# A change to a kernel

A Trainium2 kernel in raw Bass. Each change is traced through the code before it is run; then its result is given, and at the end why.

## The inputs

From the reference program:

~~~python
D_MODEL = 1024
BATCH = 1
SEQ = 1024
DEPTH = 1
M_HEADS = 4
M_V_DIM = 128
M_QK_DIM = 64
M_CHUNK = 64
A_HEADS = 8
A_HEAD_DIM = 64
WINDOWS = (128, 512, 2048)
DILATIONS = (1, 4, 16)
ROT_DIM = A_HEAD_DIM // 4
ROPE_THETA = 500000.0
MIX_WIDTH = M_HEADS * M_V_DIM + A_HEADS * A_HEAD_DIM
IN_SPLITS = (M_HEADS * M_QK_DIM, M_HEADS * M_QK_DIM, M_HEADS * M_V_DIM, M_HEADS * M_V_DIM,
             4 * M_HEADS, A_HEADS * A_HEAD_DIM, A_HEADS * A_HEAD_DIM, A_HEADS * A_HEAD_DIM)
IN_COLS = sum(IN_SPLITS)
D_FF = 2816
N_MOD = 9
HALF_STEP = 0.5
EPS = 1e-6
NEG_INF = -1e30
DEPTH_2 = 2
HEAD_DIM = 64
ATTN_W = D_MODEL // 2
N_Q_HEADS = ATTN_W // HEAD_DIM
N_KV_HEADS = N_Q_HEADS // 4
GQA_GROUP = N_Q_HEADS // N_KV_HEADS
KV_W = N_KV_HEADS * HEAD_DIM
CONV_W = D_MODEL // 4
CONV_HEADS = CONV_W // HEAD_DIM
CONV_K = 3
FFT_W = D_MODEL // 4
FFT_GROUP_DIM = 64
FFT_GROUPS = FFT_W // FFT_GROUP_DIM
MIX_W = ATTN_W + CONV_W + FFT_W
IN_W = sum(IN_SIZES)
GRID_W = 64
def setup_inputs(seed=0):
    out = dict(first_inputs(seed))
    for name, value in second_inputs(seed + 1).items():
        if name != "x":
            out[name + "_2"] = value
    return out
def setup_inputs(seed=0):
    import zlib
    import numpy as np
    out = dict(_drawn_inputs(seed))
    spreads = {}
    factors = {'g_ffn1': 8.0,
     'g_mix': 7.952,
     'g_q': 8.0,
     'g_k': 8.0,
     'g_mh': 51.436,
     'g_ffn2': 8.0,
     'g_final': 2.763,
     'b_ada_2': 8.0,
     'q_gain_2': 8.0,
     'k_gain_2': 8.0,
     'ln_b_2': 3.898}
    for name, (base, spread) in spreads.items():
        noise = np.random.default_rng([zlib.crc32(name.encode()), seed]).standard_normal(out[name].shape)
        drawn = base * np.exp(spread * noise) if base else spread * noise
        out[name] = __import__('jax').numpy.asarray(drawn.astype(out[name].dtype))
    for name, factor in factors.items():
        out[name] = (out[name] * factor).astype(out[name].dtype)
    return out
~~~

## The kernel

This version passes the check below. Parts that the changes do not touch are left out, as marked.

~~~python
from contextlib import ExitStack
import numpy as np
import concourse.bass as bass
from concourse import mybir
F32 = mybir.dt.float32
F32R = mybir.dt.float32r
ALU = mybir.AluOpType
ACT = mybir.ActivationFunctionType
AX = mybir.AxisListType
P = 128
S = 1024
D = 1024
KT = D // P
ST = S // P
HALF = 512
# ... lines 16 to 25 left out
RAW = 2
EARLY = 8
BLK = 2048
M_HEADS, M_QK, M_V = 4, 64, 128
A_HEADS, A_DIM = 8, 64
# ... lines 31 to 58 left out
    def mark(self, *event):
        self.count += self.step
        self.value[event] = self.count
        self.latest[self.owner] = (self.sem, self.count)
        return self.sem, self.step
    def at(self, *event):
        if self.dry:
            return self.sem, self.value.get(event, 1)
        return self.sem, self.value[event]
    def now(self):
        return self.sem, self.count
class Idle:
    def then_inc(self, sem, n):
        return self
    def wait_ge(self, sem, n):
        return self
# ... lines 75 to 83 left out
        self.half = [psum[:, 2 * i + h, :] for h in range(2)]
# ... lines 85 to 87 left out
        self.of, self.place = {}, {}
# ... lines 89 to 96 left out
        for before, which in waits:
# ... lines 98 to 108 left out
        self.of[key], self.place[key] = self.pairs[i], i
# ... lines 110 to 117 left out
        self.of[key] = self.pairs[b // 2].half[b % 2]
# ... lines 119 to 125 left out
        self.of[key] = self.pairs[b // 2].half[b % 2]
# ... lines 127 to 136 left out
        self.plan, self.entry, self.chunk_end = plan, entry, chunk_end
        self.index = {tag: n for n, (_, _, _, tag) in enumerate(plan)}
        self.at, self.due = 0, []
# ... lines 140 to 146 left out
        for part in range(parts_of(tag)):
# ... lines 148 to 184 left out
class Counter:
    def __init__(self):
        self.n = 0
    def next(self):
        self.n += 1
        return self.n - 1
# ... lines 191 to 229 left out
def make_plan(ins):
    plan = []
# ... lines 232 to 266 left out
        for i, (heads, half) in enumerate(OUT2_BLOCKS):
            plan.append(("w", columns(ins["w_out_2"][l][4 * heads:4 * heads + 4], half, HALF), (4, HALF), ("out2", l, i)))
    return plan
def memory(nc, ctx):
    t = Box()
    def sb(name, shape, dt, scope):
        return scope.enter_context(nc.sbuf_tensor(name, shape, dt))
# ... lines 274 to 287 left out
    t.one = sb("one", [P, 1], F32, ctx)
    t.eps = sb("eps", [P, 3], F32, ctx)
    t.sq = sb("sq", [P, S], F32, ctx)
    t.sqh = [t.sq[:, h * HALF:(h + 1) * HALF] for h in range(2)]
    t.raw = rings("w_raw", RAW, [P, BLK], F32, ctx)
    t.hi = sb("w_hi", [P, 2 * BLK], F32R, ctx)
    t.lo = sb("w_lo", [P, 2 * BLK], F32R, ctx)
# ... lines 295 to 389 left out
    def attention_tiles(name, scope, between=None):
# ... lines 391 to 413 left out
        a.th = rings(f"{name}_th", 2, [P, ST, 256], F32R, scope)
        a.tl = rings(f"{name}_tl", 2, [P, ST, 256], F32R, scope)
# ... lines 416 to 422 stand in the diff
    def mix_tiles(m, name, scope):
# ... lines 424 to 426 left out
    m = t.mix1 = Box()
    with ExitStack() as ma:
        m.mixa = split("mix1a", [P, 4, S], ma)
        with ExitStack() as sc:
            m.at = attention_tiles("attn1", sc)
        mix_tiles(m, "mix1", ma)
# ... lines 433 to 488 left out
def scratch(nc):
# ... lines 490 to 497 left out
    d.mix = nc.dram_tensor("mix_scratch", [KT, P, S], F32).ap()
# ... lines 499 to 503 left out
def program_of(nc, ctx, ins, out):
    t, d = memory(nc, ctx), scratch(nc)
    ps = Pairs(t.psum)
    plan = make_plan(ins)
    latest, point, signals = {}, {}, []
    def signal(name, owner, step=1):
        signals.append(Signal(ctx.enter_context(nc.semaphore(name)), owner, step, latest))
        return signals[-1]
    def loaded(name, owner, n):
        return [signal(f"{name}{i}", owner, 16) for i in range(n)]
# ... lines 514 to 517 left out
    tile_done, ada_turned, sum_done = (signal(n, "PE") for n in ("tile_done", "ada_turned", "sum_done"))
# ... lines 519 to 523 left out
    cs_done, w_hi, squared, guessed = (signal(n, "ACT") for n in ("cs_done", "w_hi", "squared", "guessed"))
    h_hi, gate_silu, a_hi, rope_act = (signal(n, "ACT") for n in ("h_hi", "gate_silu", "a_hi", "rope_act"))
    out_hi, staged, exped, num_hi = (signal(n, "ACT") for n in ("out_hi", "staged", "exped", "num_hi"))
    half_res, mix_hi, copied = (signal(n, "ACT") for n in ("half_res", "mix_hi", "copied"))
    ml_act, conv_act, four_act = (signal(n, "ACT") for n in ("ml_act", "conv_act", "four_act"))
    ln_squares, ln_z, ln_h, ln_hi, x_tok = (signal(n, "ACT") for n in ("ln_squares", "ln_z", "ln_h", "ln_hi", "x_tok"))
    ready, w_done, mod = (signal(n, "DVE") for n in ("ready", "w_done", "mod"))
    norm, scaled, h_lo, gated, a_lo = (signal(n, "DVE") for n in ("norm", "scaled", "h_lo", "gated", "a_lo"))
    x_new, summed, rope_dve, out_lo = (signal(n, "DVE") for n in ("x_new", "summed", "rope_dve", "out_lo"))
    maxed, num_lo, recip, res_done = (signal(n, "DVE") for n in ("maxed", "num_lo", "recip", "res_done"))
    last_scaled, added, t_sums = (signal(n, "DVE") for n in ("last_scaled", "added", "t_sums"))
# ... lines 535 to 540 stand in the diff
    ml_qk, ml_v = loaded("ml_qk_in", "SP", 4), loaded("ml_v_in", "SP", 2)
    ml_stored3 = signal("ml_last_stored", "SP", 16)
    u_in, g_in, alt_in = loaded("fo_u_in", "POOL", 2), signal("fo_g_in", "POOL", 16), signal("fo_alternating_in", "POOL", 16)
    out_stored = signal("out_stored", "SP", 16)
    row_in, gain_stored = signal("row_in", "POOL", 16), signal("gain_stored", "POOL", 16)
    table_in, gates_in, rows_stored = (signal(n, "POOL", 16) for n in ("table_in", "gates_in", "rows_stored"))
    hi_stored, lo_stored = loaded("hi_stored", "POOL", 2), loaded("lo_stored", "POOL", 2)
# ... lines 548 to 553 left out
    cols, sqh = t.cols, t.sqh
# ... lines 555 to 569 left out
    def raw_of(n):
        size = int(np.prod(plan[n][2]))
        return (t.early[n] if n < EARLY else t.raw[n % RAW])[:, 0:size]
    def landed(n):
        return (early_in[n] if n < EARLY else w_in[n % RAW]).at(n)
    place, part_before, turn, small, first, order_ = {}, {}, 0, 0, 0, []
    for n, (kind, _, shape, tag) in enumerate(plan):
        for part in range(parts_of(tag) if kind == "w" else 0):
# ... lines 578 to 580 left out
            if parts_of(tag) == 1:
                if tag[0] == "gu" and tag[2] == 0:
                    first = turn
# ... lines 584 to 596 left out
    t.mix1.at.mask = t.raw[first_out1 % RAW][:, 0:1920]
# ... lines 598 to 604 left out
    def gated_weights(n):
        tag = plan[n][3]
        return tag[0] == "out2" and OUT2_BLOCKS[tag[2]][1] == 1
    def part_split(n, part):
        tag = plan[n][3]
        if gated_weights(n):
            return tuple(v[:] for v in t.b2[tag[1]].w[tag[2] - 2])
# ... lines 612 to 617 stand in the diff
        return v.rearrange("p (f c) -> p f c", f=2) if len(src.shape) == 3 else v
    def sum_tile(m, j, k):
        return (m.kept[0][k], m.kept[1][NS + k], m.kept[1][k], m.kept[1][NS + k])[j][:]
    def tile_of(m, k, h):
        if m.kept is None:
# ... lines 623 to 638 left out
    def tensor_program(e):
        blocks = Blocks(plan, lambda n, part: None, lambda layer, i: turn_chunk(layer, i))
        def turn_chunk(layer, i):
            p = ps.take(e, ("ada", layer, i), mod, "sum", layer, i)
            e.wait_ge(*w_done.at("chunk", layer, i))
            for j in range(KT):
                mm = e.transpose(p.full[:, j * P:(j + 1) * P], t.acc[:, j * P:(j + 1) * P], ident)
# ... lines 646 to 652 stand in the diff
            for k in order:
                if ready_at is not None:
                    e.wait_ge(*ready_at(k, h))
                for i, (a, b) in enumerate(((whi, hi), (whi, lo), (wlo, hi))):
# ... lines 657 to 666 left out
                tile_done.value[("block", *(block_end if isinstance(block_end, tuple) else (block_end, 0)))] = tile_done.count
# ... lines 668 to 679 left out
        def first_products(l, m_, h, pair):
            m, key = t.b2[l], ("in2", l, m_)
            hi, lo = (lambda k, h, part=part: (m.hb if k // 4 else m.ha)[part][:, k % 4, h * HALF:(h + 1) * HALF]
# ... lines 683 to 693 left out
                tile_done.value[("block", n_, 0)] = tile_done.count
                ps.turn = 2 * (pair + 1)
        firsts = {}
        def opening(stage, stat, tiles_, hi, lo, between):
            pp, places = [], []
# ... lines 699 to 712 left out
                            tile_done.value[("block", n_, 0)] = tile_done.count
        def seven_products(n, i):
            f, stage = t.ffn[n], f"ffn{n}"
            n_ = blocks.get(("gu", n, i))
            e.wait_ge(*w_done.at(n_, 0))
# ... lines 718 to 736 left out
            product(b21, lambda k: k * 256, tokens(0, 0), True).then_inc(*tile_done.mark("first", n, i))
            product(b22, w_sum(0), sums(0), True).then_inc(*tile_done.mark("fifth", n, i))
            e.wait_ge(*copied.at("first", n, i))
# ... lines 740 to 745 left out
            product(b21, lambda k: (NS + k) * 256 + P, sums(3), False).then_inc(*tile_done.mark("block", n_, 0))
            e.wait_ge(*w_done.at(n_, 1))
# ... lines 748 to 755 left out
            tile_done.value[("block", n_, 1)] = tile_done.count
        def gemm_rows(p, key, half, whi, wlo, h, ready_at=None, between=None, block_end=None):
# ... lines 758 to 768 left out
                tile_done.value[("block", *(block_end if isinstance(block_end, tuple) else (block_end, 0)))] = tile_done.count
# ... lines 770 to 773 left out
        def ffn(n):
# ... lines 775 to 792 left out
            hi, lo = (lambda k, h: f.h[0][h][:, k, :]), (lambda k, h: f.h[1][h][:, k, :])
# ... lines 794 to 831 left out
                            tile_done.value[("block", n_, 0)] = tile_done.count
# ... lines 833 to 848 left out
                                tile_done.value[("block", n_, 0)] = tile_done.count
# ... lines 850 to 875 left out
        def proj1():
            m = t.proj1
            here("PE", "mix h")
            hi, lo = (lambda k, h: m.h[0][h][:, k, :]), (lambda k, h: m.h[1][h][:, k, :])
# ... lines 880 to 935 left out
        def ml_prepare(h):
            m = t.ml
            i, pr, lo = h % 2, h // 2, 64 * (h % 2)
# ... lines 939 to 966 left out
        def ml_outputs(h):
            m = t.ml
            i, pr, lo = h % 2, h // 2, 64 * (h % 2)
# ... lines 970 to 1000 left out
        def attention(name, mix, kv_of, a, masked, early=()):
# ... lines 1002 to 1028 left out
            def times_v(w, part):
                hd, i = (2 * w) // ST, (2 * w) % ST
                kv, z = kv_of(hd), w // 2
                if part == 0:
                    e.wait_ge(*num_lo.at(name, 2 * w + 1, 1))
# ... lines 1034 to 1040 stand in the diff
                                  stop=(part == 1 and j == ST - 1))
                if part == 1:
# ... lines 1043 to 1060 left out
        def last_sums(name, p):
            z0 = A_HEADS * ST // 4 - 2
            for j in range(2):
                e.wait_ge(*recip.at(name, "diagonal", z0 + j))
                mm = e.matmul(p.half[j], mean1024, sqh[j], start=True, stop=True)
                mm.then_inc(*sums_row.mark(name, z0 + j))
        def out_proj(m, name, at_name, tag, first_own, order, stage):
            def of(part, k):
# ... lines 1069 to 1075 stand in the diff
            for dd in range(4):
                _, whi, wlo = places[dd // 2]
                p.append(ps.take(e, ("out", name, dd), x_new, stage, dd))
                ps.keep(("out", name, dd))
                for h in range(2):
                    tile(p[dd].half[h], dd % 2, h, KT, whi, wlo, hi, lo, order=order[0:3], ready_at=ready_at if dd == 0 else None,
# ... lines 1082 to 1092 left out
                    tile_done.value[("block", n_, 0)] = tile_done.count
# ... lines 1094 to 1108 left out
                        tile_done.value[("block", n_, 0)] = tile_done.count
        def out_proj_tokens(l):
            m, name, at_name = t.b2[l], f"mix2{l}", f"attn2_{l}"
            places = [block(("out2", l, i)) for i in range(2)]
            rows = last_sums_place(at_name)
            pair = [(ps.place[at_name, "rows"] + i) % 4 for i in range(4)]
            banks = {}
            def part(j, c, ks, ends):
                if ends[0]:
                    b = (BANK_C, BANK_E)[c][j]
# ... lines 1119 to 1125 stand in the diff
                        mm = e.matmul(banks[j, c], src[a][:, k % 4, j * P:(j + 1) * P], w[:, o:o + HALF],
                                      start=(ends[0] and k == ks[0] and i == 0), stop=(ends[1] and k == ks[-1] and i == 2))
# ... lines 1128 to 1131 left out
                            tile_done.value[("block", place[0], 0)] = tile_done.count
# ... lines 1133 to 1148 left out
        def block2(l):
            m = t.b2[l]
            hi, lo = (lambda k, h, part=part: (m.hb if k // 4 else m.ha)[part][:, k % 4, h * HALF:(h + 1) * HALF]
# ... lines 1152 to 1183 left out
            ab = sqh[1].rearrange("p (g c) -> p g c", g=2)
# ... lines 1185 to 1214 left out
            pp = [ps.take(e, ("fo", l, g), four_dve, "back", l, g) for g in range(2)]
# ... lines 1216 to 1227 left out
                tile_done.value[("block", n_, 0)] = tile_done.count
# ... lines 1229 to 1234 left out
        here("PE", "attn1")
        attention("attn1", "mix1", lambda h: h, t.mix1.at, True, ml_norm(M_HEADS - 1))
        out_proj(t.mix1, "mix1", "attn1", ("out1",), 4, [4, 5, 6, 0, 1, 2, 3, 7], "mix")
        ffn(2)
        block2(0)
# ... lines 1240 to 1246 stand in the diff
                    e.wait_ge(*tile_done.at("block", *part_before[n, part]))
                hi, src = part_split(n, part)[0], part_raw(n, part)
                if not with_sums(n, part):
                    e.activation(like(src, hi), src, ACT.Identity).then_inc(*w_hi.mark(n, part))
                    return
                e.activation(hi[:, 0:BLK // 2], src, ACT.Identity).then_inc(*w_hi.mark(n, part, "plain"))
                e.wait_ge(*w_sums.at(n))
                e.activation(hi[:, BLK // 2:BLK], t.sq[:], ACT.Identity).then_inc(*w_hi.mark(n, part))
# ... lines 1255 to 1279 left out
        def squares(stage, dd, acc):
            for h in range(2):
# ... lines 1282 to 1285 left out
                e.activation(acc[:, c] if dd == 0 else sqh[h], t.x[:, dd, c], ACT.Square).then_inc(*squared.mark(stage, dd, h))
        def ffn(n):
            f, stage = t.ffn[n], f"ffn{n}"
            ish, stat = (0, "ffn1") if n == 1 else (6, "after mix")
            if n == 1:
                e.wait_ge(*ready.at("eps"))
                for k in range(KT):
                    for h in range(2):
# ... lines 1294 to 1296 left out
                        e.activation(sqh[h], t.x[:, k, h * HALF:(h + 1) * HALF], ACT.Square).then_inc(*squared.mark("x", k, h))
# ... lines 1298 to 1320 left out
            def high(i):
                e.wait_ge(*gated.at(n, i))
# ... lines 1323 to 1325 left out
                e.activation(f.ah[i % A_SLOTS][:], f.g[:], ACT.Identity).then_inc(*a_hi.mark(n, i))
# ... lines 1327 to 1336 left out
            for kind, i in ffn_order()[2:]:
                blocks.finish()
                if kind == "gu":
# ... lines 1340 to 1343 left out
                    e.wait_ge(*tile_done.at("first", n, i))
                    e.activation(copies[:, 0:HALF], up[0], ACT.Identity).then_inc(*copied.mark("first", n, i))
                    e.wait_ge(*tile_done.at("fifth", n, i))
                    e.activation(copies[:, HALF:S], up[1], ACT.Identity).then_inc(*copied.mark("fifth", n, i))
# ... lines 1348 to 1352 left out
                    e.activation(copies[:, S:S + HALF], up[0], ACT.Identity).then_inc(*copied.mark("third", n, i))
# ... lines 1354 to 1436 left out
            steps(shifted("mix", m.norm, m.h, 3, 1))
# ... lines 1438 to 1477 left out
        def ml_keys(pr):
            e.wait_ge(*ml_pe.at("k", pr))
            e.activation(t.ml.ktok[:, :, pr * P:(pr + 1) * P], ps.of[("ml k", pr)].full.rearrange("p (c k) -> p c k", c=ST),
                         ACT.Identity).then_inc(*ml_act.mark("k", pr))
# ... lines 1482 to 1536 left out
        def mix_split(m, name, at_name):
            e.wait_ge(*pv_done.at(at_name, A_HEADS * ST // 2 - 1))
            for k in range(4):
                e.wait_ge(*mix_in[k].at(name, k))
                e.activation(m.mixb[0][:, k, :], m.t[k][:], ACT.Identity).then_inc(*mix_hi.mark(name, "b", k))
        def attention(name, mix, m, tag, masked):
            n, a, mixa = A_HEADS * ST, m.at, m.mixa
# ... lines 1544 to 1551 stand in the diff
            def num_high(u):
                w = u // 2
                c = slice((u % 2) * P, (u % 2) * P + P)
                for h in range(2):
                    e.wait_ge(*num_turned.at(name, u, h))
                    if u % 2 == 0 and w >= 2 and h == 0:
                        e.wait_ge(*pv_done.at(name, w - 2))
                    e.activation(a.th[w % 2][:, 4 * h:4 * h + 4, c],
                                 ps.of[(name, "t")].half[h].rearrange("p (j q) -> p j q", j=4),
                                 ACT.Identity).then_inc(*num_hi.mark(name, u, h))
            def numerators(u):
                s, m = a.nu[u % 2], a.sm[u % 2]
                e.wait_ge(*maxed.at(name, u))
                if not masked and u >= 2:
                    e.wait_ge(*num_turned.at(name, u - 2, 1))
                e.activation(s[:], s[:] if masked else ps.of[(name, "s", u % 2)].full, ACT.Exp, bias=m[:],
                             scale=-1.0 if masked else 1.0, accum_out=a.sums[:, u:u + 1]).then_inc(*exped.mark(name, u))
            for u in range(n + 4):
                if u >= 7 and (u - 7) % 4 == 0:
                    half_result((u - 7) // 4)
                if 1 <= u < n + 1:
                    num_high(u - 1)
                if u < n:
                    numerators(u)
                if u == 4 and not masked:
                    blocks.get(("dft", tag[1], 1))
                if u >= 28 and (u - 28) % 16 == 0 and u < n:
# ... lines 1579 to 1584 stand in the diff
        def sum_of_squares(l, j, which, src, bias):
            e.activation(t.sq[:], src, ACT.Square, bias=bias, accum_out=ln_col(j, which, SQ)).then_inc(
# ... lines 1587 to 1598 left out
        def to_h(l, j):
# ... lines 1600 to 1605 left out
            for k in range(KT // 2, KT):
                c = slice(k * P, (k + 1) * P)
                e.activation(m.hf[:, c], p[:, c], ACT.Identity, scale=scale_col(l, k), bias=shift_col(l, k)).then_inc(
                    *ln_h.mark(l, j))
        def high_tokens(l, j):
# ... lines 1611 to 1613 left out
            for part, dst in enumerate((m.ha, m.hb)):
                src = m.hf[:, part * HALF:(part + 1) * HALF].rearrange("p (k q) -> p k q", k=4)
                e.activation(dst[0][:, :, j * P:(j + 1) * P], src, ACT.Identity).then_inc(*ln_hi.mark(l, j))
        def tokens_1():
# ... lines 1618 to 1642 left out
            for j in range(ST):
                e.activation(t.x[:, j, :], o[j][:], ACT.Identity, scale=ln_col(j, 0, PROD)).then_inc(*x_tok.mark(0, j))
# ... lines 1645 to 1665 left out
        def block2(l):
            m, ln = t.b2[l], f"ln{l}"
            pending, ring = [], Counter()
            for b in range(3):
                blocks.get(("in2", l, b))
                for m_ in range(2):
# ... lines 1672 to 1677 left out
                    else:
                        e.wait_ge(*tile_done.at(*key))
                        e.wait_ge(*out_lo.at(before))
                        e.activation(m.tmp[nt % 2][0], ps.of[key].full, ACT.Identity).then_inc(*rope_act.mark("raw", key))
# ... lines 1682 to 1695 left out
            for b in range(3, 11):
                blocks.get(("in2", l, b))
                if l == 1:
                    e.activation(t.x[:, b - 3, :], t.x[:, b - 3, :], ACT.Identity, scale=ALPHA).then_inc(*x_tok.mark(1, b - 3))
                for m_ in range(2):
# ... lines 1701 to 1703 left out
                    if nt < 14:
                        out = st.room(e)
                        e.wait_ge(*tile_done.at(*key))
                        e.activation(out, p.full, ACT.Identity if nt < 8 else ACT.Silu).then_inc(*staged.mark(key))
                        if nt == 8:
                            e.wait_ge(*four_pe.at("table", l))
                            e.activation(sqh[1].rearrange("p (g c) -> p g c", g=2),
                                         ps.of[("fo table", l)].full.rearrange("p (g c) -> p g c", g=2)[:, :, 0:256],
                                         ACT.Identity).then_inc(*four_act.mark("table", l))
                    elif what == 0:
# ... lines 1714 to 1716 left out
                        e.activation(m.cu[:], p.full, ACT.Identity).then_inc(*conv_act.mark("u", l, tl))
# ... lines 1718 to 1720 left out
            for g in range(2):
                e.wait_ge(*four_pe.at("u", l, g))
                e.activation(m.uh[:, g, :, :].rearrange("p a b -> p (a b)"), ps.of[("fo u", l, g)].full,
                             ACT.Identity).then_inc(*four_act.mark("u", l, g))
# ... lines 1725 to 1730 left out
            for g in range(2):
                e.wait_ge(*tile_done.at("fo", l, 1, g))
                e.activation(m.odd[:, g, :], ps.of[("fo", l, g)].half[1], ACT.Identity).then_inc(*four_act.mark("odd", l, g))
# ... lines 1734 to 1769 left out
    def vector_program(e):
        blocks = Blocks(plan, lambda n, part: take_block(n, part), lambda layer, i: end_chunk(layer, i))
# ... lines 1772 to 1777 stand in the diff
                    e.wait_ge(*w_hi.at(n, part, "plain"))
                    e.tensor_tensor(lo[:, 0:BLK // 2], src, hi[:, 0:BLK // 2].bitcast(F32),
                                    ALU.subtract).then_inc(*w_done.mark(n, part, "plain"))
                    hi, lo, src = hi[:, BLK // 2:BLK], lo[:, BLK // 2:BLK], t.sq[:]
                e.wait_ge(*w_hi.at(n, part))
                e.tensor_tensor(like(src, lo), src, like(src, hi.bitcast(F32)), ALU.subtract).then_inc(*w_done.mark(n, part))
# ... lines 1784 to 1786 left out
            e.wait_ge(*landed(n))
            for j in range(2):
# ... lines 1789 to 1792 left out
                if k == 0:
# ... lines 1794 to 1796 left out
                    e.tensor_scalar(t.acc[:], w_, cv, None, ALU.mult).then_inc(*w_done.mark(*event))
                else:
                    e.wait_ge(*w_done.now() if k % 2 else w_done.at("chunk", layer, i, k - 1))
                    e.scalar_tensor_tensor(out=t.acc[:], in0=w_, scalar=cv, in1=t.acc[:], op0=ALU.mult,
                                           op1=ALU.add).then_inc(*w_done.mark(*event))
# ... lines 1802 to 1825 left out
        def low_part(stage, k, h, src, sh, h_):
            e.wait_ge(*h_hi.at(stage, k, h))
            e.scalar_tensor_tensor(out=h_[1][h][:, k, :], in0=src, scalar=sh, in1=h_[0][h][:, k, :].bitcast(F32), op0=ALU.add,
                                   op1=ALU.subtract).then_inc(*h_lo.mark(stage, k, h))
# ... lines 1830 to 1850 left out
        def sum_squares(stage, dd, acc):
            if dd:
                for h in range(2):
# ... lines 1854 to 1857 left out
                    e.tensor_tensor(acc[:, c], acc[:, c], sqh[h], ALU.add).then_inc(*summed.mark(stage, dd, h))
        def ffn(n):
# ... lines 1860 to 1872 left out
            e.tensor_tensor(cols[:, 48:48 + NS], shifts[:, NS:2 * NS], shifts[:, 0:NS], ALU.subtract).then_inc(
                *norm.mark("shifts", stage))
            def token_sums(j):
                for k in range(NS):
                    e.wait_ge(*h_hi.at(stage, "T", j, k))
                    src, (hi, lo) = sum_tile(f.norm, j, k), (v[:, k, :] for v in f.T[j])
                    if j in (1, 2):
# ... lines 1880 to 1882 left out
                        e.scalar_tensor_tensor(out=lo, in0=src, scalar=bias, in1=hi.bitcast(F32), op0=ALU.add,
                                               op1=ALU.subtract).then_inc(*h_lo.mark(stage, "T", j))
# ... lines 1885 to 1916 left out
            for kind, i in ffn_order()[2:]:
                blocks.finish()
                if kind == "gu":
                    copies, gate, up = f.copies[i % A_SLOTS], ps.of[("gate", n, i)].half, ps.of[("up", n, i)].half
                    first, second, third = copies[:, 0:HALF], copies[:, HALF:S], copies[:, S:S + HALF]
# ... lines 1922 to 2069 left out
            steps(modulated("mix", "after ffn1", m.norm, m.h, "g_mix", 3, 4, 1))
# ... lines 2071 to 2115 left out
        def ml_prepare(h):
            m = t.ml
            i, pr, lo = h % 2, h // 2, 64 * (h % 2)
# ... lines 2119 to 2206 left out
        def mix_split(m, name):
            for k in range(4):
                e.wait_ge(*mix_hi.at(name, "b", k))
                e.tensor_tensor(m.mixb[1][:, k, :], m.t[k][:], m.mixb[0][:, k, :].bitcast(F32),
                                ALU.subtract).then_inc(*mix_lo.mark(name, "b", k))
        def attention(name, mix, m, tag, masked, early=None):
            n, a, mixa, gated_ = A_HEADS * ST, m.at, m.mixa, not masked
# ... lines 2214 to 2227 left out
            def low_parts(u):
                w, c = u // 2, slice((u % 2) * P, (u % 2) * P + P)
                for h in range(2):
                    e.wait_ge(*num_hi.at(name, u, h))
                    e.tensor_tensor(a.tl[w % 2][:, 4 * h:4 * h + 4, c], ps.of[(name, "t")].half[h].rearrange("p (j q) -> p j q", j=4),
                                    a.th[w % 2][:, 4 * h:4 * h + 4, c].bitcast(F32), ALU.subtract).then_inc(*num_lo.mark(name, u, h))
            def inverse_sums(z):
                e.wait_ge(*exped.at(name, 4 * z + 3))
                e.reciprocal(a.inv[:, 4 * z:4 * z + 4], a.sums[:, 4 * z:4 * z + 4]).then_inc(*recip.mark(name, z))
# ... lines 2237 to 2246 stand in the diff
                                ALU.subtract).then_inc(*mix_lo.mark(mix, "a", pp))
            def diagonal(z):
                e.wait_ge(*recip.at(name, z))
                e.wait_ge(*res_done.at(name, z))
                e.tensor_tensor(sqh[z % 2].rearrange("p (u q) -> p u q", u=4), ident.unsqueeze(1).to_broadcast([P, 4, P]),
                                a.inv[:, 4 * z:4 * z + 4].unsqueeze(2).to_broadcast([P, 4, P]),
                                ALU.mult).then_inc(*recip.mark(name, "diagonal", z))
            def scale_last(z):
                part = a.og[(z // 4) % 2][64:128, (z % 2) * HALF:(z % 2 + 1) * HALF]
                e.wait_ge(*sums_row.at(name, z))
                e.wait_ge(*res_done.at(name, z))
# ... lines 2258 to 2265 left out
            for u in range(n + 4):
                if u < n:
                    maximum(u)
                if u == 1 and early is not None:
                    early()
                if u == 4 and not masked:
                    blocks.get(("dft", tag[1], 1))
# ... lines 2273 to 2285 stand in the diff
            diagonal(n // 4 - 1)
            if gated_:
# ... lines 2288 to 2317 left out
        def low_tokens(l, j):
            m = t.b2[l]
            e.wait_ge(*ln_hi.at(l, j))
            for part, dst in enumerate((m.ha, m.hb)):
                c = slice(j * P, (j + 1) * P)
                src = m.hf[:, part * HALF:(part + 1) * HALF].rearrange("p (k q) -> p k q", k=4)
                e.tensor_tensor(dst[1][:, :, c], src, dst[0][:, :, c].bitcast(F32), ALU.subtract).then_inc(*ln_lo.mark(l, j))
# ... lines 2325 to 2367 left out
        def gate_weights(l):
            row = t.b2[l].gain[:, HALF:D]
            for i in (2, 3):
                n = blocks.index["out2", l, i]
                w = raw_of(n).rearrange("p (k c) -> p k c", k=4)
                e.wait_ge(*landed(n))
# ... lines 2374 to 2432 left out
        def block2(l):
# ... lines 2434 to 2463 left out
                    e.tensor_copy(m.even[:, g, 0:1], m.fu[:, g, 0:1]).then_inc(*four_dve.mark("first", l, g))
# ... lines 2465 to 2507 left out
            for g in range(2):
                hi, lo = (v[:, g, :, :].rearrange("p a b -> p (a b)") for v in (m.uh, m.ul))
# ... lines 2510 to 2583 left out
    def gpsimd_program(e):
# ... lines 2585 to 2600 left out
        def add_squares(stage, items, acc):
            place = Counter()
            for dd, h in items:
# ... lines 2604 to 2614 left out
                e.tensor_tensor(acc[:, c], acc[:, c], sqh[j % 2], ALU.add).then_inc(*summed_g.mark(stage, dd, h))
# ... lines 2616 to 2706 left out
            load_q(name, a, 1)
        def load_mix(m, name, at_name, first):
# ... lines 2709 to 2715 stand in the diff
            for u in range(n + 1):
                if u < n and u % ST == ST - 1 and u // ST + 2 < A_HEADS:
                    load_q(name, a, u // ST + 2)
                hd = (u - 10) // ST
                if u >= 10 and u % ST == 2 and hd + 2 < n_kv:
# ... lines 2721 to 2739 stand in the diff
            m, at_name, mix = t.b2[l], f"attn2_{l}", f"mix2{l}"
            if l == 0:
# ... lines 2742 to 2767 left out
            for i, n in enumerate(("cosc", "sinc", f"fm{l}0", f"fm{l}1")):
                e.dma_start(sqh[0][:, i * P:(i + 1) * P], ins["mats"][MAT[n]]).then_inc(*fo_const.mark(l))
# ... lines 2770 to 2793 left out
            fence(at_name)
            for i in range(6, 10):
                e.wait_ge(*st_stored[i % 4].at(f"p2b{l}", i))
# ... lines 2797 to 2803 stand in the diff
            row(m.lnb, ins["rows"][2 + 2 * l], "rows", l)
        def ffn(n):
            last = None
            for i in range(2, FF_TILES):
                b = next(b for b, entry in enumerate(plan) if entry[3] == ("gu", n, i))
                w = raw_of(b).rearrange("p (k m c) -> p k m c", k=KT, m=2)
                w11, w12, w21, w22 = w[:, 0:NS, 0, :], w[:, NS:2 * NS, 0, :], w[:, 0:NS, 1, :], w[:, NS:2 * NS, 1, :]
                s1, s2, s3, s4 = (t.sq[:, j * NS * P:(j + 1) * NS * P].rearrange("p (k c) -> p k c", k=NS) for j in range(4))
                e.wait_ge(*landed(b))
                if last is not None:
                    e.wait_ge(*w_done.at(last, 0))
# ... lines 2815 to 2819 left out
                e.tensor_tensor(s3, w11, w21, ALU.subtract).then_inc(*w_sums.mark(b, 3))
                e.wait_ge(*w_sums.at(b, 1))
                e.tensor_tensor(s2, s1, w11, ALU.subtract).then_inc(*w_sums.mark(b, 2))
                e.wait_ge(*w_sums.now())
                e.tensor_tensor(s4, w12, s2, ALU.subtract).then_inc(*w_sums.mark(b))
                last = b
        ffn(1)
        add_squares("ffn1", [(dd, h) for h in range(2) for dd in range(KT)], t.ffn[1].g)
        proj1()
# ... lines 2829 to 2835 stand in the diff
        row(t.acc, ins["rows"][0], "final")
        block2(0)
        block2(1)
    def sync_program(e):
        issued = [0]
        def weights(upto):
            while issued[0] < min(upto, len(plan)):
                n = issued[0]
                _, src, shape, _ = plan[n]
                dst, (sem, inc) = raw_of(n), (early_in[n] if n < EARLY else w_in[n % RAW]).mark(n)
# ... lines 2846 to 2852 stand in the diff
            return next(n for n, entry in enumerate(plan) if entry[3] == tag)
        def p1b_stored(kind, b, half=0):
            tiles_ = [entry for entry in P1B_ORDER if entry[0] in ("tile", "cols")]
            j = tiles_.index((kind, b, half))
            e.wait_ge(*st_stored[j % 2].at("p1b", j))
        def mlstm():
# ... lines 2859 to 2880 left out
            e.wait_ge(*w_done.at(first_out1))
            e.dma_start(t.mix1.at.mask[:], ins["band"]).then_inc(*at_const.mark("attn1"))
# ... lines 2883 to 2888 left out
        def attention(i, name, a, gated):
            for who in ("PE", "ACT", "DVE"):
                e.wait_ge(*passed(who, name))
            n = A_HEADS * ST // 4 - 2
            for z in range(n + 2):
                if gated and z % 4 == 2:
                    if z > 2:
                        e.wait_ge(*og_gated.at(name, z // 4 - 1))
# ... lines 2897 to 2903 stand in the diff
                    e.dma_start(d.inv[i, 4 * z:4 * z + 4, :].rearrange("u p -> p u"), a.inv[:, 4 * z:4 * z + 4],
                                allow_slow_non_contiguous=True).then_inc(*inv_out[z % 2].mark(name, z))
                if 1 <= z <= n:
                    y = z - 1
                    e.wait_ge(*inv_out[y % 2].at(name, y))
                    if y >= 2:
                        e.wait_ge(*og_scaled.at(name, y - 2))
                    hh = (y // 2) % 2
                    e.dma_start(a.rs[y % 2][64 * hh:64 * hh + 64, :],
                                d.inv[i, 4 * y:4 * y + 4, :].rearrange("u p -> (u p)").unsqueeze(0).to_broadcast(
                                    [64, HALF])).then_inc(*inv_in[y % 2].mark(name, y))
# ... lines 2915 to 2923 left out
        e.wait_ge(*maxed.at("attn1", A_HEADS * ST - 1))
# ... lines 2925 to 2941 left out
    block = ctx.enter_context(nc.Block())
# ... lines 2943 to 3064 left out
def program(nc, arrays):
    ins = {}
    for n, v in arrays.items():
        ins[n[3:]] = nc.dram_tensor(n, list(v.shape), mybir.dt.from_np(v.dtype), kind="ExternalInput").ap()
# ... lines 3069 to 3079 left out
~~~

## The check

Each version is built for the chip and then run in the instruction-level simulator with its race detector on. The run must end, and the outputs must be finite and agree with the reference within bounds. A version can fail by a data race, a semaphore race, a deadlock, NaN or inf, wrong values, a read of memory that it has not written, or a refusal by the build. The simulator fills memory that was never written with NaN and refuses most reads of bytes that still belong to an earlier tile. The race detector takes semaphore waits and drains, with what follows from them, as order. Queue order serves between TensorE's matmuls and transposes, except in the row-tile case below; on another engine it does not order a compute instruction's write after an earlier compute instruction's read, whatever the distance. It also counts as data races, when nothing orders them, two engines on one PSUM bank and 32-partition quadrant, reads included; two matmuls from different row tiles of one tiling mode into one bank and quadrant; and two Pool instructions in which different Q7 cores both read or both write the same 16 partitions, the cores being counted from each operand's start partition. A wait on an engine's compute instruction covers its earlier compute instructions. Most reads of SBUF or PSUM bytes last written under another tensor's name are refused, padding included.

## Change 1, to the kernel above

~~~diff
--- before.py
+++ after.py
@@ -416,7 +416,7 @@
         a.sm = rings(f"{name}_sm", 2, [P, 1], F32, scope)
         a.sums = sb(f"{name}_sums", [P, A_HEADS * ST], F32, scope)
         a.inv = sb(f"{name}_inv", [P, A_HEADS * ST], F32, scope)
-        a.tm = [t.sqh[i][0:64, :] for i in range(2)]
+        a.tm = [t.sqh[i] for i in range(2)]
         a.rs = rings(f"{name}_rows", 2, [P, HALF], F32, scope)
         a.og = [sb(f"{name}_o", [P, S], F32, scope), t.acc if between else sb(f"{name}_o1", [P, S], F32, scope)]
         return a
@@ -535,6 +535,8 @@
     mix_lo, ml_dve, conv_dve, four_dve = (signal(n, "DVE") for n in ("mix_lo", "ml_dve", "conv_dve", "four_dve"))
     ln_cols, ln_x, ln_dve, ln_lo, w_gained = (signal(n, "DVE") for n in ("ln_cols", "ln_x", "ln_dve", "ln_lo", "w_gained"))
     og_scaled, og_gated, summed_g = (signal(n, "Pool") for n in ("og_scaled", "og_gated", "summed_g"))
+    w_low, heads_lo = (signal(n, "Pool") for n in ("w_low", "heads_lo"))
+    halves_in = loaded("halves_joined", "POOL", 2)
     const_in, x_in = signal("const_in", "SP", 16), loaded("x_in", "SP", 2)
     w_in, early_in = loaded("w_in", "SP", RAW), loaded("w_early_in", "SP", EARLY)
     ml_const, minus_M_in = signal("ml_const_in", "SP", 16), loaded("ml_minus_M_in", "SP", 4)
@@ -612,6 +614,16 @@
         return t.hi[:, place[n, part]], t.lo[:, place[n, part]]
     def halves_of(n):
         return part_split(n, 0)
+    def low_by_pool(n):
+        return plan[n][3] in (("out1", 1), ("out2", 0, 0), ("out2", 0, 1), ("out2", 1, 0), ("out2", 1, 1))
+    def block_at(tag):
+        return next(b for b, entry in enumerate(plan) if entry[3] == tag)
+    def split_done(n):
+        return w_low.at(n) if low_by_pool(n) else w_done.at(n)
+    def low_heads(mix, pp):
+        return heads_lo.at(mix, pp) if pp < A_HEADS // 2 - 1 else mix_lo.at(mix, "a", pp)
+    def joined_by_dma(z):
+        return z < A_HEADS * ST // 4 - 2
     def with_sums(n, part):
         return parts_of(plan[n][3]) == 2 and plan[n][3][0] == "gu" and part == 0
     def like(src, v):
@@ -646,7 +658,7 @@
             mm.then_inc(*ada_turned.mark(layer, i))
         def block(tag):
             n = blocks.get(tag)
-            e.wait_ge(*w_done.at(n))
+            e.wait_ge(*split_done(n))
             return n, *halves_of(n)
         def tile(bank, m, h, n, whi, wlo, hi, lo, width=256, order=None, ready_at=None, ends=(True, True)):
             order = order or list(range(n))
@@ -1034,7 +1046,7 @@
                     if i == 0 and (hd == 0 or kv != kv_of(hd - 1)):
                         e.wait_ge(*v_in[kv % 2].at(name, kv))
                     if w % 2 == 0 and z >= 2:
-                        e.wait_ge(*res_done.at(name, z - 2))
+                        e.wait_ge(*half_res.at(name, z - 2))
                 for j in range(ST):
                     mm = e.matmul(p_o.half[z % 2][:, (w % 2) * 256:(w % 2 + 1) * 256], a.v[kv % 2][:, j, :],
                                   (a.th, a.tl)[part][w % 2][:, j, :], start=(part == 0 and j == 0),
@@ -1069,7 +1081,7 @@
                 src = m.mixa if first_own <= k < first_own + 4 else m.mixb
                 return src[part][:, k % 4, :]
             def ready_at(k, h):
-                return mix_lo.at(name, "a" if first_own <= k < first_own + 4 else "b", k % 4)
+                return low_heads(name, k % 4) if first_own <= k < first_own + 4 else mix_lo.at(name, "b", k % 4)
             hi, lo = ((lambda k, h, part=part: of(part, k)[:, h * HALF:(h + 1) * HALF]) for part in range(2))
             places = [block(tag + (c,)) for c in range(2)]
             p = []
@@ -1119,7 +1131,7 @@
                     banks[j, c] = ps.take_bank_at(e, 2 * pair[b // 2] + b % 2, ("out", name, j, c), ln_x, "gained", l, j, c)
                 for k in ks:
                     if j == 0 and c == 0:
-                        e.wait_ge(*mix_lo.at(name, "ab"[k // 4], k % 4))
+                        e.wait_ge(*(mix_lo.at(name, "b", k % 4) if k // 4 else low_heads(name, k)))
                     src = m.mixb if k // 4 else m.mixa
                     (whi, wlo), o = places[2 * c + k // 4][1:], (k % 4) * HALF
                     for i, (a, w) in enumerate(((0, whi), (0, wlo), (1, whi))):
@@ -1240,7 +1252,17 @@
         block2(1)
     def scalar_program(e):
         blocks = Blocks(plan, lambda n, part: round_weights(n, part), lambda layer, i: None)
+        def high_piece(n, j):
+            if j == 0:
+                e.wait_ge(*landed(n))
+                if part_before[n, 0] is not None:
+                    e.wait_ge(*tile_done.at("block", *part_before[n, 0]))
+            c = slice(j * BLK // 4, (j + 1) * BLK // 4)
+            e.activation(part_split(n, 0)[0][:, c], raw_of(n)[:, c], ACT.Identity).then_inc(
+                *w_hi.mark(n, 0, *(() if j == 3 else (j,))))
         def round_weights(n, part):
+            if low_by_pool(n):
+                return
             if plan[n][0] == "w":
                 e.wait_ge(*(w_gained.at(n) if gated_weights(n) else landed(n)))
                 if part_before[n, part] is not None:
@@ -1544,8 +1566,12 @@
             def half_result(z):
                 e.wait_ge(*pv_done.at(name, 2 * z + 1))
                 if z >= 2:
-                    e.wait_ge(*res_done.at(name, z - 2))
-                e.activation(a.tm[z % 2], ps.of[(name, "o")].half[z % 2][64:128, :], ACT.Identity).then_inc(*half_res.mark(name, z))
+                    e.wait_ge(*og_scaled.at(name, z - 2))
+                if joined_by_dma(z):
+                    e.activation(a.tm[z % 2], ps.of[(name, "o")].half[z % 2], ACT.Identity).then_inc(*half_res.mark(name, z))
+                else:
+                    e.activation(a.tm[z % 2][0:64, :], ps.of[(name, "o")].half[z % 2][64:128, :],
+                                 ACT.Identity).then_inc(*half_res.mark(name, z))
             def heads_high(pp):
                 e.wait_ge(*(og_scaled.at(name, min(4 * pp + 3, n // 4 - 3)) if masked else og_gated.at(name, pp)))
                 e.activation(mixa[0][:, pp, :], a.og[pp % 2][:], ACT.Identity).then_inc(*mix_hi.mark(mix, "a", pp))
@@ -1579,6 +1605,10 @@
                     heads_high((u - 28) // 16)
                 if u == ST:
                     blocks.get(tag + (0,))
+                if 16 <= u < 20 and not masked:
+                    high_piece(blocks.index[tag + (0,)], u - 16)
+                if 32 <= u < 36:
+                    high_piece(blocks.index[tag + (1,)], u - 32)
             mix_split(m, mix, name)
             e.wait_ge(*last_scaled.at(name, n // 4 - 1))
             heads_high(n // 16 - 1)
@@ -1772,6 +1802,8 @@
         chunk_before = [None]
         def take_block(n, part):
             kind, _, _, tag = plan[n]
+            if low_by_pool(n):
+                return
             if kind == "w":
                 (hi, lo), src = part_split(n, part), part_raw(n, part)
                 if with_sums(n, part):
@@ -2237,10 +2269,8 @@
             def results(z):
                 hh, pp = (z // 2) % 2, z // 4
                 e.wait_ge(*half_res.at(name, z))
-                if z % 4 == 0 and pp >= 2:
-                    e.wait_ge(*mix_lo.at(mix, "a", pp - 2))
                 e.tensor_tensor(a.og[pp % 2][64 * hh:64 * hh + 64, (z % 2) * HALF:(z % 2 + 1) * HALF],
-                                ps.of[(name, "o")].half[z % 2][0:64, :], a.tm[z % 2], ALU.add).then_inc(*res_done.mark(name, z))
+                                ps.of[(name, "o")].half[z % 2][0:64, :], a.tm[z % 2][0:64, :], ALU.add).then_inc(*res_done.mark(name, z))
             def heads_low(pp):
                 e.wait_ge(*mix_hi.at(mix, "a", pp))
                 e.tensor_tensor(mixa[1][:, pp, :], a.og[pp % 2][:], mixa[0][:, pp, :].bitcast(F32),
@@ -2273,13 +2303,12 @@
                 if u == 4 and masked:
                     ml_drained(e)
                 if u >= 7 and (u - 7) % 4 == 0:
-                    results((u - 7) // 4)
+                    if not joined_by_dma((u - 7) // 4):
+                        results((u - 7) // 4)
                 if 1 <= u < n + 1:
                     low_parts(u - 1)
                 if u >= 4 and u % 4 == 0 and u <= n:
                     inverse_sums(u // 4 - 1)
-                if u >= 29 and (u - 29) % 16 == 0 and u < n:
-                    heads_low((u - 29) // 16)
                 if u == ST:
                     blocks.get(tag + (0,))
             diagonal(n // 4 - 2)
@@ -2709,7 +2738,7 @@
             e.wait_ge(*scored.at(at_name, A_HEADS * ST - 1))
             for k in range(4):
                 e.dma_start(m.t[k][:], d.mix[first + k]).then_inc(*mix_in[k].mark(name, k))
-        def attention(name, mix, m, first, n_kv, gated):
+        def attention(name, mix, m, first, n_kv, gated, tag):
             a = m.at
             n = A_HEADS * ST
             load_kv(name, a, 1)
@@ -2721,19 +2750,50 @@
                     load_kv(name, a, hd + 2)
                 if u == n:
                     load_mix(m, mix, name, first)
+                if u >= 8 and u % 4 == 0 and joined_by_dma(u // 4 - 2):
+                    z = u // 4 - 2
+                    own, other = ((slice(0, 64), slice(64, P)), (slice(64, P), slice(0, 64)))[(z // 2) % 2]
+                    e.wait_ge(*half_res.at(name, z))
+                    e.dma_start(a.tm[z % 2][own, :], a.tm[z % 2][other, :], accum_op=ALU.add).then_inc(
+                        *halves_in[z % 2].mark(name, z))
                 if u >= 12 and u % 4 == 0:
                     z = u // 4 - 3
                     hh, pp = (z // 2) % 2, z // 4
-                    part = a.og[pp % 2][64 * hh:64 * hh + 64, (z % 2) * HALF:(z % 2 + 1) * HALF]
-                    e.wait_ge(*res_done.at(name, z))
+                    of = slice(64 * hh, 64 * hh + 64)
+                    part = a.og[pp % 2][of, (z % 2) * HALF:(z % 2 + 1) * HALF]
+                    e.wait_ge(*halves_in[z % 2].at(name, z))
                     e.wait_ge(*inv_in[z % 2].at(name, z))
-                    e.tensor_tensor(part, part, a.rs[z % 2][64 * hh:64 * hh + 64, :], ALU.mult).then_inc(*og_scaled.mark(name, z))
+                    if z % 4 == 0 and pp >= 2:
+                        e.wait_ge(*heads_lo.at(mix, pp - 2))
+                    if u >= 36 and u % 16 == 4:
+                        e.wait_ge(*heads_lo.at(mix, (u - 36) // 16))
+                    if u == 24 and gated:
+                        e.wait_ge(*split_done(block_at((tag[0], tag[1], 0))))
+                    if u == 40:
+                        e.wait_ge(*split_done(block_at(tag + (1,))))
+                    e.tensor_tensor(part, a.tm[z % 2][of, :], a.rs[z % 2][of, :], ALU.mult).then_inc(*og_scaled.mark(name, z))
                     if gated and (z % 4 == 3 or u == n):
                         of = slice(0, 64) if u == n else slice(0, P)
                         e.wait_ge(*at_gate.at(name, pp))
                         e.wait_ge(*og_scaled.now())
                         e.tensor_tensor(a.og[pp % 2][of, :], a.og[pp % 2][of, :], a.g[of, :], ALU.mult).then_inc(
                             *og_gated.mark(name, pp))
+                if u >= 32 and (u - 32) % 16 == 0 and u <= n:
+                    pp = (u - 32) // 16
+                    e.wait_ge(*og_scaled.now())
+                    e.wait_ge(*mix_hi.at(mix, "a", pp))
+                    e.tensor_tensor(m.mixa[1][:, pp, :], a.og[pp % 2][:], m.mixa[0][:, pp, :].bitcast(F32),
+                                    ALU.subtract).then_inc(*heads_lo.mark(mix, pp))
+                if u == 22 and gated:
+                    low_weights((tag[0], tag[1], 0))
+                if u == 38:
+                    low_weights(tag + (1,))
+        def low_weights(tag):
+            n = block_at(tag)
+            hi, lo = part_split(n, 0)
+            e.wait_ge(*og_scaled.now())
+            e.wait_ge(*w_hi.at(n, 0))
+            e.tensor_tensor(lo, raw_of(n), hi.bitcast(F32), ALU.subtract).then_inc(*w_low.mark(n))
         def row(dst, src, *event):
             e.dma_start(dst[:], src.unsqueeze(0).to_broadcast([P, D])).then_inc(*row_in.mark(*event))
         def block2(l):
@@ -2797,7 +2857,7 @@
             e.wait_ge(*fo_stored.at(l))
             e.wait_ge(*gain_stored.at())
             row(m.gain, d.gain[l], "gain", l)
-            attention(at_name, mix, m, 4, 2, True)
+            attention(at_name, mix, m, 4, 2, True, ("out2", l))
             e.wait_ge(*og_gated.now())
             e.wait_ge(*last_scaled.at(at_name, A_HEADS * ST // 4 - 1))
             row(m.lng, ins["rows"][1 + 2 * l], "g", l)
@@ -2829,7 +2889,7 @@
         mlstm()
         fence("attn1")
         ml_drained(e)
-        attention("attn1", "mix1", t.mix1, 0, A_HEADS, False)
+        attention("attn1", "mix1", t.mix1, 0, A_HEADS, False, ("out1",))
         add_squares("mix", [(dd, h) for h in range(2) for dd in range(4, KT)], t.mix1.acc)
         ffn(2)
         e.wait_ge(*ada_turned.at(2, N_ADA2 - 1))
@@ -2846,7 +2906,7 @@
                 if len(shape) == 2:
                     dst = dst.rearrange("p (a b) -> p a b", a=shape[0])
                 if n >= EARLY + RAW:
-                    e.wait_ge(*w_done.at(n - RAW))
+                    e.wait_ge(*split_done(n - RAW))
                 e.dma_start(dst, src).then_inc(sem, inc)
                 issued[0] += 1
         def first_block(tag):
@@ -2897,7 +2957,7 @@
                     else:
                         e.wait_ge(*fo_stored.at(i - 1))
                     e.dma_start(a.g[:], d.proj[10 + z // 4]).then_inc(*at_gate.mark(name, z // 4))
-                if gated and z == 4:
+                if gated and z == 11:
                     weights(first_block(("out2", i - 1, 0)) + 2 * RAW)
                 if z < n:
                     e.wait_ge(*recip.at(name, z))
~~~

### Trace

1. The hunks in order.
 - `a.tm` grows from `t.sqh[i][0:64, :]` to all 128 rows of each half of `t.sq`.
 - New signals are `w_low`, `heads_lo` (Pool, step 1) and `halves_in[0..1]` (DMA, step 16).
 - New helpers: `low_by_pool`, `block_at`, `split_done`, `low_heads`, `joined_by_dma`. With n=64, z runs 0..15 and `joined_by_dma` holds for z<14.
 - PE: `block` waits `split_done`; `times_v` waits `half_res(z-2)` instead of `res_done(z-2)`; the output products wait `low_heads`.
 - ACT: `high_piece` rounds quarters of 512 columns; `round_weights` skips Pool blocks; `half_result` copies the whole 128x512 bank for z<14.
 - DVE: `take_block` skips those blocks; `results` runs only for z=14,15; the in-loop `heads_low` and one `mix_lo` wait go.
 - Pool: an accumulating DMA joins the halves, the scale reads `a.tm`, and `heads_lo` and `low_weights` are added.
 - SP: the raw-slot wait becomes `split_done(n - RAW)`; a prefetch moves from z==4 to z==11.

2. Values of the join. The old sum was bank rows 0:64 plus rows 64:128. For z=0, `(z//2)%2`=0, so own is 0:64 and other is 64:128; for z=2 they swap. Either way own receives the same sum. Pool then writes `part` from `a.tm[z % 2][of, :]` with `of` equal to own. z=13 gives hh=0, pp=3, rows 0:64 of `og[1]`; z=14,15 give hh=1, filled by DVE `results`. Every element of `og` is still produced.

3. Legality of the join. Source and destination are both fp32 SBUF, disjoint rows, [64,512], issued from gpsimd. The Trainium skill's DMA page ties accumulate to the software path and asks that another access of the same bytes wait for the semaphore. ACT's write is waited by `half_res.at(name, z)`, and Pool's read waits `halves_in[z % 2].at(name, z)`.

4. Reuse of `a.tm`. Could ACT write z+2 while DMA z or scale z still uses the slot? `half_result` waits `og_scaled.at(name, z - 2)`, and that scale waited `halves_in` for z-2. At z=14 and 15 it needs `og_scaled` 12 and 13, issued at u=60 and u=64; both exist. Two joins on one semaphore, z and z+2, are ordered by the same chain, so no increment can satisfy the wrong wait.

5. PSUM. PE refills `half[z % 2]` after `half_res(z-2)`; z-2 is at most 13, where ACT was the only reader. At z=14 ACT reads bank 0, then DVE reads it after `half_res(14)`; ACT's z=15 copy is in bank 1. No bank is shared at one time.

6. The removed DVE waits. Pool writes `og[0]` at z=8 and `og[1]` at z=12, each first waiting `heads_lo.at(mix, pp - 2)`, which itself waited `mix_hi`. DVE `results(14)` writes `og[1][64:128]` with no such wait. Is it ordered after Pool's `heads_lo(1)` read? `half_res(14)` waited `og_scaled(12)`, whose instruction waited `heads_lo(1)`; the chain closes it. `diagonal(14)` writes `sqh[0]` after `res_done(14)`, itself after `og_scaled(12)`. `diagonal(15)` follows `og_scaled(13)` the same way.

7. Pool core mapping. An operand starting at partition 64 uses cores 0..3 where a full one uses cores 4..7.
 - u=20 (z=2, hh=1) to full `low_weights` at u=22: closed by `og_scaled.now()`.
 - u=22 to z=3 at u=24: gated wait on `split_done`.
 - Gated multiply at u=24, full: waits `og_scaled.now()`.
 - `heads_lo(0)` at u=32 to z=6 at u=36: `u % 16 == 4` waits `heads_lo(0)`, which through `mix_hi` also covers the gated multiply.
 - z=6 to `low_weights` at u=38: `og_scaled.now()`; then z=7 at u=40 waits `split_done`.
 - `heads_lo(1)` at u=48 to z=10 at u=52: u=52 is 4 modulo 16, index 1.
 - `heads_lo(2)` at u=64: waits `og_scaled.now()`, and no hh=1 scale follows in that call. hh=0 scales keep the core mapping of a full operand.

8. Deadlock on heads. ACT u=28 waits `og_scaled(3)` or `og_gated(0)`, Pool u=24. That needs `halves_in(3)`, from ACT u=19, and `inv_in(3)`, from DVE u=16 through SP. Pool u=32 then waits ACT u=28. At the end, Pool u=64 needs `half_res(13)`, ACT u=59, which needs `og_scaled(11)`, Pool u=56; `heads_lo(2)` needs ACT u=60, which needs only u=56. No cycle.

9. Deadlock on weights. Pool u=22 waits the last piece from ACT u=19; Pool u=38 waits ACT u=35. SP's call reaches first_block+3, needing `w_low` of out2 block 1 at Pool u=38. Pool up to u=36 needs `inv_in(6)`, sent in SP's iteration z=7, before z=11. Left at z==4, SP would have waited for Pool u=38 while Pool needed later rows, so the move is needed.
 Are out2 blocks 0 and 1 issued before z=11? The issuing lines are left out. In the old program the z=4 call waited for `w_done` of both, with `inv_in(3)` behind it, and ACT's u=28 needed `inv_in(3)`. Block 1 therefore had to be split before ACT u=28. Splitting it at the printed `get` at u=8 would require issue before z=4, since recip 3 comes at DVE u=16. The exact lookahead of `Blocks` is unseen, but nothing printed leads to a stall.

10. Weight bytes. `high_piece` waits `landed` and the old block's `tile_done` before writing the hi slot. Pool writes the lo slot after `w_hi`, so after the same PE reads. The raw slot is refilled only after `split_done(n - RAW)`. `out1` 1 occupies the raw slot that does not hold the mask. Pieces cover 4x512=2048 columns and the last marks `w_hi(n, 0)`. Pool's new operands are all SBUF, with no PSUM.

11. Consumers. `low_heads` gives `heads_lo` for pp 0..2 and `mix_lo` "a",3 for pp 3, matching the Pool loop's u=32,48,64. The tail DVE call for pp 3 is in left-out lines. Rows 64:128 of `t.sq` newly written at z=0,1 shared earlier full-width users with rows 0:64 where those are printed; other earlier users are left out.
 After the loop, the wait on `last_scaled` before `row(m.lng, ...)` no longer covers the pp=2 low part by DVE's own order. If nothing else covers it, only an overlap of `lng` with `og[0]` or `mixa` would matter, and that placement is not printed.

12. The riskiest new access is the accumulating DMA on `a.tm` against ACT's next copy. It is closed by `e.wait_ge(*og_scaled.at(name, z - 2))`, behind the `halves_in` wait. The Pool core crossings each have a wait. The forecast is a pass, with residual risk in the unseen block lookahead and buffer overlaps.

Verdict before the run: it passes the check (chance of passing: 70 in 100).

### Result

The version passed the check.

## Why change 1 passed

A near version failed with a data race:

~~~text
RaceCondition: Serialization hazard (Pool instruction with Q7 core 4 reading SBUF partitions 64-79 then Pool instruction with Q7 core 0 reading SBUF partitions 64-79): the earlier instruction is Pool instruction #212 and engine Pool is only synchronized with Pool instructions through #211 when the current instruction issues; two Q7 cores both reading, or both writing, the same 16 SBUF partitions at the same time can corrupt data and hang the Pool engine (seen on trn2 hardware). Make the Pool engine wait for the earlier instruction's completion before it issues the current one.
Earlier instruction:
[cut]
~~~

From that version to this one:

~~~diff
--- before.py
+++ after.py
@@ -617,4 +617,6 @@
     def low_by_pool(n):
         return plan[n][3] in (("out1", 1), ("out2", 0, 0), ("out2", 0, 1), ("out2", 1, 0), ("out2", 1, 1))
+    def block_at(tag):
+        return next(b for b, entry in enumerate(plan) if entry[3] == tag)
     def split_done(n):
         return w_low.at(n) if low_by_pool(n) else w_done.at(n)
@@ -2764,4 +2766,10 @@
                     if z % 4 == 0 and pp >= 2:
                         e.wait_ge(*heads_lo.at(mix, pp - 2))
+                    if u >= 36 and u % 16 == 4:
+                        e.wait_ge(*heads_lo.at(mix, (u - 36) // 16))
+                    if u == 24 and gated:
+                        e.wait_ge(*split_done(block_at((tag[0], tag[1], 0))))
+                    if u == 40:
+                        e.wait_ge(*split_done(block_at(tag + (1,))))
                     e.tensor_tensor(part, a.tm[z % 2][of, :], a.rs[z % 2][of, :], ALU.mult).then_inc(*og_scaled.mark(name, z))
                     if gated and (z % 4 == 3 or u == n):
@@ -2773,4 +2781,5 @@
                 if u >= 32 and (u - 32) % 16 == 0 and u <= n:
                     pp = (u - 32) // 16
+                    e.wait_ge(*og_scaled.now())
                     e.wait_ge(*mix_hi.at(mix, "a", pp))
                     e.tensor_tensor(m.mixa[1][:, pp, :], a.og[pp % 2][:], m.mixa[0][:, pp, :].bitcast(F32),
@@ -2781,6 +2790,7 @@
                     low_weights(tag + (1,))
         def low_weights(tag):
-            n = next(b for b, entry in enumerate(plan) if entry[3] == tag)
+            n = block_at(tag)
             hi, lo = part_split(n, 0)
+            e.wait_ge(*og_scaled.now())
             e.wait_ge(*w_hi.at(n, 0))
             e.tensor_tensor(lo, raw_of(n), hi.bitcast(F32), ALU.subtract).then_inc(*w_low.mark(n))
~~~

The easiest place to break is Pool's change of operand start. `heads_lo` subtractions, `low_weights` and the gated multiply (except its last, at u=64, on rows 0:64) read all 128 partitions, so core 4 takes partitions 64-79. A scale with hh=1 starts at partition 64, so core 0 takes them. The Trainium skill's GPSIMD page says program order is no barrier between Q7 cores, and the message gives the rule for two cores reading one group.

The near version's message has core 4 first and core 0 second: a full operand, then an hh=1 scale. That direction is closed here by `e.wait_ge(*heads_lo.at(mix, (u - 36) // 16))` at u=36 and 52, and by the `split_done` waits at u=24 (gated) and u=40. The message does not name the pair. Likely it is the `heads_lo` for pp=0 at u=32 and the scale of z=6 at u=36 in attn1. There the join of z=7 waits `half_res(7)`, which waited `og_scaled(5)`, the scale issued just before that subtraction; this fits Pool being synchronized only up to the instruction before #212. The join of z=6 was issued before the subtraction, so its semaphore does not cover it.

The opposite direction is held by `e.wait_ge(*og_scaled.now())` before `heads_lo` and in `low_weights`; for `heads_lo` the wait on `mix_hi`, which both versions have, already covers the last hh=1 scale. No run shows those waits missing alone.

On a chip. No chip run of this version is shown, and a pass in the simulator leaves that open.

The trace in hindsight. The forecast was right. Step 7 decided it: it listed the Pool crossings by u and z and named the lines that the near version lacks. Step 7 leaves out some crossings, such as the scale of z=7 at u=40 to `heads_lo` for pp=1 at u=48, which `og_scaled.now()` also covers. Step 9 rested on the left-out body of `Blocks` and step 11 on unprinted placements. The pass settles both doubts for the simulator: no stall arose from the prefetch at z==11, and `row(m.lng, ...)` met no reported conflict.

To carry over. When work moved to Pool mixes operands that start at partition 0 and at partition 64, list each change of start in issue order, in both directions, and look for a wait on the earlier Pool instruction's completion at each one.
